# Transformer trunk with multi-branch mixer and grouped mixture-of-experts layers

A Trainium2 kernel in raw Bass, and a series of changes to it. Each change is traced through the code, then its result is given.

Each engine runs its own program in a loop over the layers. SP streams weight units into a ring of four `raw` slots, first the mixer's `units_a` and then `units_m` for each of `NPASS` expert passes. ScalarE copies a unit into a rounded high part, DVE subtracts to get the low part, and PE multiplies with three matmuls per product into PSUM banks that ScalarE and DVE read back. Routing ends in a small table `tab`, which DVE writes once per layer and which SP, ScalarE and DVE read with `value_load` to choose the group and the tile of a pass. Counting semaphores order the engines: `split_done`, `hi_done`, `unit_used` and `landed` move the ring, and named ones such as `tab_ready` and `n2_t` order single steps.

## The inputs

The reference program's inputs, by name, type and shape:

~~~text
x: float32 [1, 256, 1024]
positions: int32 [1, 256]
norm1_g: float32 [2, 1024]
w_in: float32 [2, 1024, 2304]
sgu_ln_g: float32 [2, 256]
sgu_ln_b: float32 [2, 256]
sgu_w: float32 [2, 4, 128, 128]
sgu_b: float32 [2, 4, 128]
q_norm_g: float32 [2, 64]
k_norm_g: float32 [2, 64]
sinks: float32 [2, 4]
conv3_w: float32 [2, 3, 256]
conv31_w: float32 [2, 31, 256]
conv31_b: float32 [2, 256]
cnorm_g: float32 [2, 256]
cnorm_b: float32 [2, 256]
w_branch: float32 [2, 4, 256, 1024]
w_gate: float32 [2, 1024, 4096]
b_gate: float32 [2, 4096]
w_o: float32 [2, 1024, 1024]
norm2_g: float32 [2, 1024]
w_group: float32 [2, 1024, 4]
b_group: float32 [2, 4]
w_expert: float32 [2, 1024, 16]
b_expert: float32 [2, 16]
w_e_gate: float32 [2, 16, 1024, 256]
w_e_up: float32 [2, 16, 1024, 256]
w_e_down: float32 [2, 16, 256, 1024]
~~~

## The kernel

This version passes the check below. Parts that the changes do not touch are left out, as marked.

~~~python
from contextlib import ExitStack
import numpy as np
import concourse.bass as bass
from concourse import mybir
F32 = mybir.dt.float32
F32R = mybir.dt.float32r
I32 = mybir.dt.int32
ALU = mybir.AluOpType
ACT = mybir.ActivationFunctionType
AX = mybir.AxisListType.X
P = 128
EPS = 1e-6
ROPE_THETA = 500000.0
NEG = -1.0e30
RAW = 4
PART = 4
UNIT = 2048
DMAS = 2
def trunk(nc, x_in, positions, norm1_g, w_in, sgu_ln_g, sgu_ln_b, sgu_w, sgu_b, q_norm_g, k_norm_g, sinks,
          conv3_w, conv31_w, conv31_b, cnorm_g, cnorm_b, w_branch, w_gate, b_gate, w_o,
          norm2_g, w_group, b_group, w_expert, b_expert, w_e_gate, w_e_up, w_e_down, out):
    DEPTH, D, D_IN = w_in.shape
    SEQ = x_in.shape[1]
    T = SEQ // P
    KT = D // P
    NBR, MIX = w_branch.shape[1], w_branch.shape[2]
    CT = MIX // P
    GS = sgu_w.shape[1]
    HD = q_norm_g.shape[1]
    NQ = sinks.shape[1]
    NKV = (D_IN - 7 * MIX - NQ * HD) // (2 * HD)
    NH = NQ + NKV
    ROT = HD // 4
    HALF = ROT // 2
    K3, K31 = conv3_w.shape[1], conv31_w.shape[1]
    NG = w_group.shape[2]
    NE = w_expert.shape[2]
    EPG = NE // NG
    F = w_e_gate.shape[3]
    FT = F // P
    NR = NG + NE
# ... lines 42 to 47 left out
    NA, NM = len(units_a), len(units_m)
    NPASS = NG + 1
# ... lines 50 to 52 left out
        def __init__(self, l, passes, moe):
            self.l, self.passes, self.moe = l, passes, moe
        def unit(self, n):
            return (self.l + 1) * NA + self.passes * NM + n if self.moe else self.l * NA + self.passes * NM + n
        def ring(self, n):
            return self.unit(n) + (RAW if (n == 0 and not self.moe) else 1)
        def slot(self, n, ring):
            return ((NA if self.moe else 0) + n) % ring
        def landed(self, n):
            s = self.slot(n, RAW)
            in_a = len([i for i in range(NA) if i % RAW == s])
            if self.moe:
                before = len([i for i in range(n + 1) if (NA + i) % RAW == s])
                return 16 * DMAS * ((self.l + 1) * in_a + self.passes * (NM // RAW) + before)
            before = len([i for i in range(n + 1) if i % RAW == s])
            return 16 * DMAS * (self.l * in_a + self.passes * (NM // RAW) + before)
    with ExitStack() as ctx:
        def sb(name, shape, dt=F32):
            return ctx.enter_context(nc.sbuf_tensor(name, shape, dt))
        def sem(name):
            return ctx.enter_context(nc.semaphore(name))
# ... lines 74 to 102 left out
        NROW = K31 + 3 + K3
# ... lines 104 to 117 left out
        sgsel = sb("sgsel", [GS, MIX])
        s12 = sb("s12", [16, 2])
        bsel_f = y_tmp
        bsel = sb("bsel", [16, 8, P], F32R)
        mhalf = sb("mhalf", [P, 16])
        posi = sb("posi", [P, T], I32)
        cos_sin = sb("cos_sin", [P, 2, T, HALF])
        ssq = sb("ssq", [P, T])
        rstd = sb("rstd", [P, T])
        v_mu = sb("v_mu", [P, T])
        v_ss = sb("v_ss", [P, T])
        v_rs = sb("v_rs", [P, T])
        qkss = sb("qkss", [P, T * NH])
        qkrs = sb("qkrs", [P, T * NH])
        st = sb("st", [P, 8, T, NQ])
        small = d_acc[:, :, :].rearrange("p c s -> p (c s)")
        at_small = [0]
        def take(n):
            at_small[0] += n
            return small[:, at_small[0] - n:at_small[0]]
# ... lines 138 to 180 left out
        bank = [ctx.enter_context(nc.psum_tensor(f"bank{i}", [P, 512], F32)) for i in range(8)]
# ... lines 182 to 192 left out
        def S(name):
            if name not in names:
                names[name] = sem(name)
            return names[name]
        DVE_STEPS = 156
        class Steps:
            def __init__(self, eng, s):
                self.eng, self.s, self.n = eng, s, 0
                self.base = 0
            def at(self, base):
                self.base, self.n = base, 0
            def do(self, ins):
                ins.then_inc(self.s, 1)
                self.n += 1
                self.eng.wait_ge(self.s, self.base + self.n)
            def mark(self, ins):
                ins.then_inc(self.s, 1)
                self.n += 1
                return self.n
            def upto(self, n):
                self.eng.wait_ge(self.s, self.base + n)
        block = ctx.enter_context(nc.Block())
        @block.sync
        def _(sp):
# ... lines 217 to 219 left out
            def mixer_parameters(l):
                sp.dma_start(g1[:, :], norm1_g[l].rearrange("(p c) -> p c", c=KT)).then_inc(par_a, 16)
                sp.dma_start(lng[:, :], row(sgu_ln_g, l)).then_inc(par_a, 16)
                sp.dma_start(lnb[:, :], row(sgu_ln_b, l)).then_inc(par_a, 16)
                sp.dma_start(sgw[:, :, :], sgu_w[l].rearrange("g t s -> t g s")).then_inc(par_a, 16)
                sp.dma_start(sgb[:, :], sgu_b[l]).then_inc(par_a, 16)
                sp.dma_start(qg[:, :], row(q_norm_g, l)).then_inc(par_a, 16)
                sp.dma_start(kg[:, :], row(k_norm_g, l)).then_inc(par_a, 16)
                sp.dma_start(snk[:, :], row(sinks, l)).then_inc(par_a, 16)
                r = 0
                for w, k in ((conv31_w, K31), (conv31_b, 1), (cnorm_g, 1), (cnorm_b, 1), (conv3_w, K3)):
                    src = w[l] if k > 1 else w[l].unsqueeze(0)
                    sp.dma_start(rows[r:r + k, :], src).then_inc(par_a, 16)
                    r += k
                bgv = b_gate[l].rearrange("(n c) -> n c", c=512)
                sp.dma_start(bg_raw[0:8, :], bgv).then_inc(par_a, 16)
                sp.dma_start(bg_raw[8:16, :], bgv).then_inc(par_a, 16)
            def row(w, l):
                return w[l].unsqueeze(0).to_broadcast([P, w.shape[1]])
            def router_parameters(l):
                sp.dma_start(wr[:, :, 0:NG], w_group[l].rearrange("(p c) e -> p c e", c=KT)).then_inc(par_r, 16)
                sp.dma_start(wr[:, :, NG:NR], w_expert[l].rearrange("(p c) e -> p c e", c=KT)).then_inc(par_r, 16)
                sp.dma_start(rb[0:NG, :], b_group[l].unsqueeze(1)).then_inc(par_r, 16)
                sp.dma_start(rb[NG:NR, :], b_expert[l].unsqueeze(1)).then_inc(par_r, 16)
                sp.dma_start(g2[:, :], norm2_g[l].rearrange("(p c) -> p c", c=KT)).then_inc(par_r, 16)
            def load(at, n, kind, i, h, l, e=None):
                slot = at.slot(n, RAW)
                sp.wait_ge(split_done, at.ring(n))
                dst = raw[:, slot, :]
                for j in range(DMAS):
                    if kind == "in":
                        d = dst.rearrange("p (c m) -> p c m", c=4)[:, 2 * j:2 * j + 2, :]
                        s = w_in[l].rearrange("(p c) m -> p c m", c=KT)[:, 4 * h + 2 * j:4 * h + 2 * j + 2,
                                                                       512 * i:512 * i + 512]
                    elif kind == "in_last":
                        d = dst.rearrange("p (c m) -> p c m", c=8)[:, 4 * j:4 * j + 4, :]
                        s = w_in[l].rearrange("(p c) m -> p c m", c=KT)[:, 4 * j:4 * j + 4, 512 * i:512 * i + 256]
                    elif kind == "gate":
                        d = dst.rearrange("p (c m) -> p c m", c=4)[:, 2 * j:2 * j + 2, :]
                        s = w_gate[l].rearrange("(p c) m -> p c m", c=KT)[:, 4 * h + 2 * j:4 * h + 2 * j + 2,
                                                                         512 * i:512 * i + 512]
                    elif kind == "branch":
                        d = dst[:, 1024 * j:1024 * j + 1024]
                        s = w_branch[l, i, P * j:P * j + P, :]
                    elif kind == "out":
                        d = dst[:, 1024 * j:1024 * j + 1024]
                        s = w_o[l, P * (2 * i + j):P * (2 * i + j + 1), :]
                    elif kind == "gu":
                        d = dst[:, 1024 * j:1024 * j + 1024].rearrange("p (c f) -> p c f", c=4)
                        w = (w_e_gate, w_e_up)[j]
                        s = w[l, e].rearrange("(p c) f -> p c f", c=KT)[:, 4 * h:4 * h + 4, :]
                    else:
                        d = dst[:, 1024 * j:1024 * j + 1024]
                        s = w_e_down[l, e, P * j:P * j + P, :]
                    sp.dma_start(d, s).then_inc(landed[slot], 16)
            mixer_parameters(0)
            router_parameters(0)
            with sp.Fori(0, DEPTH) as l:
                at = At(l, NPASS * l, False)
                for n, (kind, i, h) in enumerate(units_a):
                    load(at, n, kind, i, h, l)
                with sp.Fori(0, NG) as g:
                    at = At(l, NPASS * l + g, True)
                    for n, (kind, i, h) in enumerate(units_m):
                        if n == NM - 1:
                            sp.wait_ge(S("tab_ready"), l + 1)
                        load(at, n, kind, i, h, l, g * EPG + i)
                g = sp.value_load(tab[0:1, 0, NG:NG + 1], min_val=0, max_val=NG - 1)
                at = At(l, NPASS * l + NG, True)
                for n, (kind, i, h) in enumerate(units_m):
                    load(at, n, kind, i, h, l, g * EPG + i)
                nxt = (l + 1) % DEPTH
                sp.wait_ge(S("x_mid"), 4 * (l + 1))
                mixer_parameters(nxt)
                sp.wait_ge(S("g_dve"), 4 * (l + 1))
                sp.wait_ge(S("g_act"), 4 * (l + 1))
                router_parameters(nxt)
            for t in range(T):
                sp.wait_ge(S("x_out"), 4 * (DEPTH - 1) + 2 * t + 2)
                sp.dma_start(out[0, P * t:P * t + P, :], x[:, t, :]).then_inc(stored, 16)
# ... lines 300 to 303 left out
        def _(pool):
            k = [0]
            def step(ins):
                ins.then_inc(pool_consts, 1)
                k[0] += 1
                pool.wait_ge(pool_consts, k[0])
# ... lines 310 to 346 left out
            for half in range(2):
# ... lines 348 to 352 left out
                    step(g.affine_select(out=v, in_=v, compare_op=ALU.not_equal, fill=1.0, base=-off - 4 * half,
                                         pattern=[[-1, 4], [0, P]], channel_multiplier=1))
                g.memset(mhalf[:, :], -0.5).then_inc(consts, 1)
            def power(ready, n, dst, src, width, done, l):
                pool.wait_ge(S(ready), l + 1)
                g.tensor_tensor(dst, src, mhalf[:, 0:width], ALU.pow).then_inc(S(done), 1)
            pool.wait_ge(consts, 2)
            with pool.Fori(0, DEPTH) as l:
                power("n1_ms", 0, rstd[:, :], ssq[:, :], T, "n1_rs", l)
                power("v_ms", 0, v_rs[:, :], v_ss[:, :], T, "v_rs_done", l)
                power("qk_ms", 0, qkrs[:, :], qkss[:, :], T * NH, "qk_rs", l)
                power("n2_ms", 0, rstd[:, :], ssq[:, :], T, "n2_rs", l)
            pool.drain()
        @block.scalar
        def _(act):
            a = nc.scalar
            def hi(at, n):
                slot = at.slot(n, RAW)
                act.wait_ge(landed[slot], at.landed(n))
                act.wait_ge(unit_used, at.ring(n))
                a.activation(w_hi[:, at.slot(n, PART), :], raw[:, slot, :], ACT.Copy).then_inc(hi_done, 1)
            def used(at, n):
                act.wait_ge(unit_used, at.unit(n) + PART + 1)
            def sum_squares(l, n):
                for t in range(T):
                    a.activation(xn[:, t, :, :].rearrange("p k s -> p (k s)"), x[:, t, :], ACT.Square,
                                 accum_out=ssq[:, t:t + 1]).then_inc(S(n + "_ssq"), 1)
            def scale_rows(l, n, t):
                act.wait_ge(S(n + "_rs"), l + 1)
                a.activation(xn[:, t, :, :], x[:, t, :].rearrange("q (p c) -> q c p", c=KT), ACT.Identity,
                             scale=rstd[:, t:t + 1]).then_inc(S(n + "_xa"), 1)
# ... lines 384 to 386 left out
            with act.Fori(0, DEPTH) as l:
# ... lines 388 to 393 left out
                a.activation(bg_hi[:, :], bg_raw[:, :], ACT.Copy).then_inc(S("bg_hi_done"), 1)
                for k in range(KT):
                    act.wait_ge(S("n1_t"), 4 * l + k // 2 + 1)
                    a.activation(h_hi[:, k, :], bank[4 + k // 2][:, 256 * (k % 2):256 * (k % 2) + 256], ACT.Identity,
                                 scale=g1[:, k:k + 1]).then_inc(S("h_hi_done"), 1)
                for n in range(1, 6):
                    hi(at, n)
                used(at, 1)
                a.activation(u_t[:, :], bank[0][:, :], ACT.Gelu_apprx_tanh).then_inc(S("win_act"), 1)
                for t in range(T):
                    last = a.activation(v_n[:, t, :], bank[1][:, MIX * t:MIX * t + MIX], ACT.Gelu_apprx_tanh,
                                        accum_out=v_mu[:, t:t + 1])
                last.then_inc(S("win_act"), 1)
                hi(at, 6)
                hi(at, 7)
                used(at, 3)
                for t in range(T):
                    a.activation(qkv[:, t, :], bank[2 + t][:, :], ACT.Copy).then_inc(S("win_act"), 1)
                hi(at, 8)
                hi(at, 9)
                used(at, 5)
                a.activation(c_b[:, :, :].rearrange("p c s -> p (c s)"), bank[0][:, :], ACT.Copy).then_inc(S("win_act"), 1)
                a.activation(c_gate[:, :, :].rearrange("p c s -> p (c s)"), bank[1][:, :],
                             ACT.Copy).then_inc(S("win_act"), 1)
                hi(at, 10)
                hi(at, 11)
                hi(at, 12)
                used(at, 8)
                a.activation(d_sig[:, :, :].rearrange("p c s -> p (c s)"), bank[0][:, :],
                             ACT.Sigmoid).then_inc(S("win_act"), 1)
                def gate(b):
                    used(at, G0 + 2 * b + 1)
                    for t in range(T):
                        if b == 6 and t == 0:
                            act.wait_ge(S("o_done"), l + 1)
                        a.activation(gates[:, b, t, :], bank[(G0 + 2 * b + t) % 4][:, :],
                                     ACT.Sigmoid).then_inc(S("gates_done"), 1)
# ... lines 431 to 440 left out
                for t in range(T):
                    for h in range(NQ):
                        a.activation(sc[t][:, h, :], sc[t][:, h, :], ACT.Exp, bias=st[:, 1, t, h:h + 1],
                                     accum_out=st[:, 2, t, h:h + 1]).then_inc(S("exp_done"), 1)
                a.activation(st[:, 4, :, :].rearrange("p t h -> p (t h)"), st[:, 3, :, :].rearrange("p t h -> p (t h)"),
                             ACT.Exp).then_inc(S("exp_done"), 1)
# ... lines 447 to 495 left out
                for t in range(T):
                    act.wait_ge(S("x_mid"), 4 * l + 2 * t + 2)
                    a.activation(xn[:, t, :, :].rearrange("p k s -> p (k s)"), x[:, t, :], ACT.Square,
                                 accum_out=ssq[:, t:t + 1]).then_inc(S("n2_ssq"), 1)
                scale_rows(l, "n2", 0)
                for t in range(T):
# ... lines 502 to 507 left out
                for k in (0, 1, 4, 5):
                    act.wait_ge(S("n2_t"), 4 * l + k // 2 + 1)
                    a.activation(h32[:, k, :], bank[4 + k // 2][:, 256 * (k % 2):256 * (k % 2) + 256], ACT.Identity,
                                 scale=g2[:, k:k + 1]).then_inc(S("h32_act"), 1)
                act.wait_ge(S("gd_done"), l + 1)
                a.activation(r4[:, 2, :, :].rearrange("p t g -> p (t g)"), r4[:, 1, :, :].rearrange("p t g -> p (t g)"),
# ... lines 514 to 525 left out
                with act.Fori(0, NPASS) as p:
                    tile = act.value_load(tab[0:1, 1, bass.ds(p, 1)], min_val=0, max_val=NG - 1)
                    PP = NPASS * l + p
# ... lines 529 to 531 left out
                    def silu(e):
                        act.wait_ge(unit_used, at.unit((1, 3, 6, 9)[e]) + PART + 1)
                        a.activation(sil[:, e % 2, :], bank[6 + e % 2][:, 0:F], ACT.Silu).then_inc(S("sil_done"), 1)
                    def hidden(e):
                        act.wait_ge(S("hid_tp"), EPG * PP + e + 1)
                        a.activation(hd_hi[:, e % 2, :, :].rearrange("p f s -> p (f s)"), bank[6 + e % 2][:, 0:F],
                                     ACT.Copy).then_inc(S("hd_hi_done"), 1)
# ... lines 539 to 560 left out
        def _(dve):
            v = nc.vector
            step = Steps(dve, dve_step)
            def lo(at, n):
                slot, part = at.slot(n, RAW), at.slot(n, PART)
                dve.wait_ge(hi_done, at.unit(n) + 1)
                v.tensor_tensor(w_lo[:, part, :], raw[:, slot, :], w_hi[:, part, :].bitcast(F32),
                                ALU.subtract).then_inc(split_done, 1)
            def bc(ap, shape, axis):
                return ap.unsqueeze(axis).to_broadcast(shape)
            v.memset(dpad[:, :, 0:K31 - 1], 0.0).then_inc(split_done, RAW)
# ... lines 572 to 601 left out
            for i in range(3):
                step.do(v.tensor_copy(tab_f[:, i, 0:NG], widx[:, 1, :]))
            v.memset(y_tmp[:, 0:1], 0.0).then_inc(S("x_ready"), 1)
            n_first = step.n
            def rstd_input(l, n):
                dve.wait_ge(S(n + "_ssq"), T * (l + 1))
                v.tensor_scalar(ssq[:, :], ssq[:, :], 1.0 / D, EPS, ALU.mult, ALU.add).then_inc(S(n + "_ms"), 1)
            def scale_rows(l, n, t):
                dve.wait_ge(S(n + "_rs"), l + 1)
                v.tensor_scalar(xn[:, t, :, :], x[:, t, :].rearrange("q (p c) -> q c p", c=KT), rstd[:, t:t + 1], None,
                                ALU.mult).then_inc(S(n + "_xd"), 1)
            with dve.Fori(0, DEPTH) as l:
# ... lines 614 to 622 left out
                for k in range(KT):
                    dve.wait_ge(S("h_hi_done"), KT * l + 2 * (k // 2) + 2)
                    v.scalar_tensor_tensor(out=h_lo[:, k, :], in0=bank[4 + k // 2][:, 256 * (k % 2):256 * (k % 2) + 256],
                                           scalar=g1[:, k:k + 1], in1=h_hi[:, k, :].bitcast(F32),
                                           op0=ALU.mult, op1=ALU.subtract).then_inc(S("h_lo_done"), 1)
                lo(at, 1)
                lo(at, 2)
                dve.wait_ge(S("sgw_tp"), l + 1)
                v.tensor_tensor(sgw_t[:, :, :], bank[4][:, :].rearrange("p (g t) -> p g t", g=GS),
                                bc(upto[:, :], [P, GS, P], 1), ALU.mult).then_inc(S("sgw_done"), 1)
                dve.wait_ge(S("cols_tp"), l + 1)
                v.tensor_copy(cols[:, :, :], bank[5][:, 0:CT * NROW].rearrange("p (c r) -> p c r", c=CT)).then_inc(S("cols_done"), 1)
                lo(at, 3)
                lo(at, 4)
                lo(at, 5)
                dve.wait_ge(S("win_act"), 7 * l + 2)
                step.do(v.tensor_scalar(v_mu[:, :], v_mu[:, :], -1.0 / MIX, None, ALU.mult))
                for t in range(T):
                    step.do(v.tensor_scalar(v_n[:, t, :], v_n[:, t, :], v_mu[:, t:t + 1], None, ALU.add))
                v_sq = y_tmp[:, :].rearrange("p (t c) -> p t c", t=T)
                step.do(v.tensor_tensor(v_sq, v_n[:, :, :], v_n[:, :, :], ALU.mult))
                step.do(v.tensor_reduce(v_ss[:, :], v_sq, AX, ALU.add))
                v.tensor_scalar(v_ss[:, :], v_ss[:, :], 1.0 / MIX, EPS, ALU.mult, ALU.add).then_inc(S("v_ms"), 1)
                lo(at, 6)
                dve.wait_ge(S("v_rs_done"), l + 1)
                for t in range(T):
                    step.do(v.scalar_tensor_tensor(out=v_n[:, t, :], in0=v_n[:, t, :], scalar=v_rs[:, t:t + 1],
                                                   in1=lng[:, :], op0=ALU.mult, op1=ALU.mult))
                v.tensor_tensor(v_n[:, :, :], v_n[:, :, :], bc(lnb[:, :], [P, T, MIX], 1), ALU.add).then_inc(S("vn_done"), 1)
                lo(at, 7)
                dve.wait_ge(S("win_act"), 7 * l + 4)
                qkin = qkv[:, :, 0:NH * HD].rearrange("p t (h d) -> p t h d", h=NH)
                step.do(v.tensor_tensor(qk[:, :, :, :], qkin, qkin, ALU.mult))
                step.do(v.tensor_reduce(qkss[:, :], qk[:, :, :, :].rearrange("p t h d -> p (t h) d"), AX, ALU.add))
                v.tensor_scalar(qkss[:, :], qkss[:, :], 1.0 / HD, EPS, ALU.mult, ALU.add).then_inc(S("qk_ms"), 1)
                lo(at, 8)
                lo(at, 9)
# ... lines 660 to 680 left out
                used(7)
                dve.wait_ge(S("win_act"), 7 * l + 6)
                v.tensor_tensor(bx[:, :, K3 - 1:], bank[2][:, :].rearrange("p (c s) -> p c s", c=CT), c_b[:, :, :],
                                ALU.mult).then_inc(S("win_dve"), 1)
                lo(at, 11)
                lo(at, 12)
                dve.wait_ge(S("win_act"), 7 * l + 7)
                v.tensor_tensor(dpad[:, :, K31 - 1:], bank[3][:, :].rearrange("p (c s) -> p c s", c=CT), d_sig[:, :, :],
                                ALU.mult).then_inc(S("win_dve"), 1)
# ... lines 690 to 735 left out
                step.do(v.tensor_tensor(st[:, 3, :, :], bc(snk[:, :], [P, T, NQ], 1), st[:, 0, :, :], ALU.subtract))
                v.tensor_scalar(st[:, 1, :, :], st[:, 0, :, :], -1.0, None, ALU.mult).then_inc(S("mx_done"), 1)
                lo(at, 15)
                lo(at, 16)
# ... lines 740 to 745 left out
                for t in range(T):
                    v.tensor_tensor(sc[t], sc[t], bc(st[:, 5, t, :], [P, NQ, (t + 1) * P], 2), ALU.mult).then_inc(S("p_done"), 1)
                lo(at, 17)
                taps(4, 9)
# ... lines 750 to 756 left out
                for i, (src, n) in enumerate(((u_t[:, :], 0), (yc_out, 2))):
                    dve.wait_ge(S("y_hi_done"), 4 * l + i + 1)
                    v.tensor_tensor(y_lo[:, n, :], src, y_hi[:, n, :].bitcast(F32), ALU.subtract).then_inc(S("y_lo_done"), 1)
                taps(24, 28)
                lo(at, 22)
                taps(28, K31)
                dve.wait_ge(S("y_hi_done"), 4 * l + 3)
                v.tensor_tensor(y_lo[:, 1, :], bank[6][:, :], y_hi[:, 1, :].bitcast(F32), ALU.subtract).then_inc(S("y_lo_done"), 1)
                lo(at, 23)
                step.upto(step.n)
# ... lines 767 to 771 left out
                dve.wait_ge(S("dvar_done"), l + 1)
                v.tensor_scalar(dn[0], bank[5][:, 0:SEQ], 1.0 / MIX, EPS, ALU.mult, ALU.add).then_inc(S("dv_done"), 1)
                dve.wait_ge(S("dr0_done"), l + 1)
                step.do(v.tensor_tensor(dn[2], dn[1], dn[1], ALU.mult))
                step.do(v.tensor_tensor(dn[2], dn[2], dn[0], ALU.mult))
                step.do(v.tensor_scalar(dn[2], dn[2], -0.5, 1.5, ALU.mult, ALU.add))
                step.do(v.tensor_tensor(dn[1], dn[1], dn[2], ALU.mult))
                v.tensor_tensor(d_acc[:, :, :], d_acc[:, :, :], bc(dn[1], [P, CT, SEQ], 1), ALU.mult).then_inc(S("dx_done"), 1)
                lo(at, 25)
                lo(at, 26)
                dve.wait_ge(S("y_hi_done"), 4 * (l + 1))
                v.tensor_tensor(y_lo[:, 3, :], d_sig[:, :, :].rearrange("p c s -> p (c s)"), y_hi[:, 3, :].bitcast(F32),
                                ALU.subtract).then_inc(S("y_lo_done"), 1)
                lo(at, 27)
                lo(at, 28)
# ... lines 787 to 819 left out
                for q in range(4):
                    dve.wait_ge(S("m_hi_done"), 4 * l + q + 1)
                    v.tensor_tensor(h_lo[:, 2 * q:2 * q + 2, :].rearrange("p k s -> p (k s)"), bank[q][:, :],
                                    h_hi[:, 2 * q:2 * q + 2, :].rearrange("p k s -> p (k s)").bitcast(F32),
                                    ALU.subtract).then_inc(S("m_lo_done"), 1)
                lo(at, 32)
                used(NA - 1)
                for i in range(4):
                    xs = x[:, i // 2, 512 * (i % 2):512 * (i % 2) + 512]
                    v.tensor_tensor(xs, bank[4 + i][:, :], xs, ALU.add).then_inc(S("x_mid"), 1)
                rstd_input(l, "n2")
                scale_rows(l, "n2", 1)
                for t in range(T):
                    dve.wait_ge(S("xt_hi_done"), T * l + t + 1)
                    v.tensor_tensor(xt_lo[:, t, :, :], xn[:, t, :, :], xt_hi[:, t, :, :].bitcast(F32),
                                    ALU.subtract).then_inc(S("xt_lo_done"), 1)
                dve.wait_ge(par_r, 16 * 5 * (l + 1))
                for k in (2, 3, 6, 7):
                    dve.wait_ge(S("n2_t"), 4 * l + k // 2 + 1)
                    v.tensor_scalar(h32[:, k, :], bank[4 + k // 2][:, 256 * (k % 2):256 * (k % 2) + 256], g2[:, k:k + 1], None,
                                    ALU.mult).then_inc(S("h32_dve"), 1)
                dve.wait_ge(S("lt_done"), l + 1)
                v.tensor_scalar(lt[:, :], bank[0][0:NR, 0:SEQ], rb[:, 0:1], None, ALU.add).then_inc(S("lt_sb"), 1)
                dve.wait_ge(S("lg_tp"), l + 1)
                step.do(v.tensor_copy(lg[:, :, :], bank[1][:, 0:T * NR].rearrange("p (t r) -> p t r", t=T)))
                gl = lg[:, :, 0:NG]
                el = lg[:, :, NG:NR].rearrange("p t (g e) -> p t g e", g=NG)
                b4 = lambda ap: bc(ap, [P, T, NG], 2)
                wi = lambda i: bc(widx[:, i, :], [P, T, NG], 1)
                def first_max(dst, val, m, i):
                    step.do(v.tensor_reduce(m, val, AX, ALU.max))
                    step.do(v.tensor_tensor(dst, val, b4(m), ALU.is_equal))
                    step.do(v.tensor_tensor(dst, dst, wi(0), ALU.mult))
                    step.do(v.tensor_reduce(r1[:, i, :], dst, AX, ALU.max))
                    step.do(v.tensor_tensor(dst, dst, b4(r1[:, i, :]), ALU.is_equal))
                goh, gm = r4[:, 0], r1[:, 0]
                first_max(goh, gl, gm, 1)
                v.tensor_tensor(r4[:, 1], gl, b4(gm), ALU.subtract).then_inc(S("gd_done"), 1)
                v.tensor_copy(r4[:, 3], goh).then_inc(S("goh_done"), 1)
                step.do(v.tensor_tensor(pr, el, bc(goh, [P, T, NG, EPG], 3), ALU.mult))
# ... lines 860 to 863 left out
                first_max(oh2, e2, r1[:, 5], 6)
                v.tensor_tensor(r1[:, 7, :], r1[:, 5, :], r1[:, 3, :], ALU.subtract).then_inc(S("dm_done"), 1)
                dve.wait_ge(S("ge_done"), l + 1)
                step.do(v.tensor_reduce(r1[:, 9, :], r4[:, 2], AX, ALU.add))
# ... lines 868 to 886 left out
                for t in range(T):
                    v.tensor_scalar(sel[:, t, :], iota[:, :], r1[:, 17, t:t + 1], None, ALU.is_equal).then_inc(S("sel_done"), 1)
                for t in range(T):
                    v.tensor_scalar(diag[:, t, :], ident[:, :], r1[:, 17, t:t + 1], None, ALU.mult).then_inc(S("diag_done"), 1)
                dve.wait_ge(S("x2_done"), l + 1)
                step.do(v.tensor_scalar(r1[:, 18, :], r1[:, 8, :], 1.0, None, ALU.add))
# ... lines 893 to 899 left out
                step.do(v.tensor_tensor(cmf[:, :, 4:8], r4[:, 9], b4(ov), ALU.mult))
                v.tensor_tensor(cmf[:, :, 0:4], r4[:, 9], cmf[:, :, 4:8], ALU.subtract).then_inc(S("cmf_done"), 1)
                dve.wait_ge(S("cm_hi_done"), l + 1)
                v.tensor_tensor(cmr[:, :, 8:16], cmf[:, :, :], cmr[:, :, 0:8].bitcast(F32), ALU.subtract).then_inc(S("cm_lo_done"), 1)
                step.do(v.tensor_scalar(cnt[:, 1, :], cnt[:, 0, :], float(P), None, ALU.is_gt))
                step.do(v.tensor_tensor(cnt[:, 2, :], cnt[:, 1, :], widx[:, 1, :], ALU.mult))
# ... lines 906 to 908 left out
                step.do(v.tensor_scalar(tab_f[:, 2, NG:NG + 1], tab_f[:, 1, NG:NG + 1], float(NG), None, ALU.add))
                v.tensor_copy(tab[:, :, :], tab_f[:, :, :]).then_inc(S("tab_ready"), 1)
                dve.wait_ge(S("posb_done"), l + 1)
                step.do(v.tensor_copy(posb[:, :], bank[3][:, 0:SEQ]))
                dve.wait_ge(S("cw_done"), l + 1)
                step.do(v.tensor_copy(cwf[:, :, :], bank[0][:, 0:NG * 16].rearrange("p (g n) -> p g n", g=NG)))
                step.do(v.tensor_tensor(cwt[:, :, :].rearrange("p (m g) e -> p g m e", m=2),
                                        cwf[:, :, 0:8].rearrange("p g (m e) -> p g m e", m=2),
                                        cwf[:, :, 8:16].rearrange("p g (m e) -> p g m e", m=2), ALU.add))
                for k in range(1, KT, 2):
                    if k == KT - 1:
                        dve.wait_ge(S("tab_ready"), l + 1)
                    dve.wait_ge(S("g_tp"), KT * l + k + 1)
                    v.tensor_scalar(xg[:, k, :], bank[4 + k % 4][:, :], g2[:, k:k + 1], None, ALU.mult).then_inc(S("g_dve"), 1)
                assert step.n == DVE_STEPS, ("dve steps of a layer", step.n)
                with dve.Fori(0, NPASS) as p:
                    PP = NPASS * l + p
                    tile = dve.value_load(tab[0:1, 1, bass.ds(p, 1)], min_val=0, max_val=NG - 1)
                    cw = dve.value_load(tab[0:1, 2, bass.ds(p, 1)], min_val=0, max_val=2 * NG - 1)
                    at = At(l, PP, True)
                    dve.wait_ge(S("gp_hi"), PP + 1)
                    v.tensor_tensor(g_lo[:, :, :], xg[:, :, bass.ds(tile * P, P)], g_hi[:, :, :].bitcast(F32),
                                    ALU.subtract).then_inc(S("gp_lo"), 1)
                    cwf2 = cwt.rearrange("p q e -> p (q e)")
                    def hidden(e):
                        dve.wait_ge(S("sil_done"), EPG * PP + e + 1)
                        v.scalar_tensor_tensor(out=hid[:, e % 2, :], in0=sil[:, e % 2, :],
                                               scalar=cwf2[:, bass.ds(cw * EPG + e, 1)], in1=bank[6 + e % 2][:, F:2 * F],
                                               op0=ALU.mult, op1=ALU.mult).then_inc(S("hid_done"), 1)
                    def hidden_lo(e):
                        dve.wait_ge(S("hd_hi_done"), EPG * PP + e + 1)
                        v.tensor_tensor(hd_lo[:, e % 2, :, :].rearrange("p f s -> p (f s)"), bank[6 + e % 2][:, 0:F],
                                        hd_hi[:, e % 2, :, :].rearrange("p f s -> p (f s)").bitcast(F32),
                                        ALU.subtract).then_inc(S("hd_lo_done"), 1)
                    for n in range(0, 4):
                        lo(at, n)
# ... lines 945 to 959 left out
                    hidden_lo(3)
                    v.tensor_scalar(sel_t, posb[:, :], icol[:, bass.ds(tile, 1)], None, ALU.is_equal).then_inc(S("selt_done"), 1)
                    for h in range(2):
                        dve.wait_ge(S("z_hi_done"), 2 * PP + h + 1)
                        v.tensor_tensor(z_lo[:, 512 * h:512 * h + 512], bank[4 + h][:, :],
                                        z_hi[:, 512 * h:512 * h + 512].bitcast(F32), ALU.subtract).then_inc(S("z_lo_done"), 1)
                dve.wait_ge(S("scattered"), NPASS * (l + 1))
                for i in range(4):
                    xs = x[:, i // 2, 512 * (i % 2):512 * (i % 2) + 512]
                    v.tensor_tensor(xs, bank[i][:, :], xs, ALU.add).then_inc(S("x_out"), 1)
                dve.wait_ge(S("x_out"), 4 * (l + 1))
                v.memset(y_tmp[:, 0:1], 0.0).then_inc(S("x_ready"), 1)
        @block.tensor
        def _(pe):
            mm = nc.tensor.matmul
            tp = nc.tensor.transpose
            def ready(at, n):
                pe.wait_ge(split_done, at.unit(n) + RAW + 1)
            def three(ps, a2, b2, first, last, shared=False):
                mm(ps, a2[0], b2[0], start=first, stop=False, skip_group_check=shared)
                mm(ps, a2[1], b2[0], start=False, stop=False, skip_group_check=shared)
                return mm(ps, a2[0], b2[1], start=False, stop=last, skip_group_check=shared)
            def parts(at, n, shape, **kw):
                s = at.slot(n, PART)
                return [w[:, s, :].rearrange(shape, **kw) for w in (w_hi, w_lo)]
            def both(pair, *ix):
                return [w[(slice(None),) + ix] for w in pair]
            H = [h_hi, h_lo]
            pe.wait_ge(consts, 2)
            with pe.Fori(0, DEPTH) as l:
# ... lines 990 to 1005 left out
                last.then_inc(S("cols_tp"), 1)
                def tokens(job, b2, k, t, first, last, col=0, n=512, shared=False):
                    return three(bank[job][:, col:col + n], both(H, k, slice(P * t, P * t + P)), b2, first, last, shared)
                def channels(job, wp, k, kk, f, first, last):
                    fb = f % 2
                    return three(bank[job][:, 256 * fb:256 * fb + 256], both(wp, kk, slice(P * f, P * f + P)),
                                 both(H, k), first and fb == 0, last, True)
                for b in range(4):
                    for h in range(2):
                        n = 2 * b + h
                        if h == 0 and b >= 2:
                            pe.wait_ge(S("win_act"), 7 * l + 2 * (b - 1))
                        ready(at, n)
                        wp = parts(at, n, "p (c m) -> p c m", c=4)
# ... lines 1020 to 1074 left out
                def score(ps, h, tq, tk):
                    r = slice(HD * (h // 2), HD * (h // 2) + HD)
                    return mm(ps, qk_t[r, tq, P * (h % 2):P * (h % 2) + P], qk_t[r, tk, 2 * P:3 * P], start=True, stop=True)
# ... lines 1078 to 1135 left out
                Y = [y_hi, y_lo]
# ... lines 1137 to 1179 left out
                        last.then_inc(S("n2_t"), 1)
                pe.wait_ge(par_r, 16 * 5 * (l + 1))
                pe.wait_ge(S("h32_act"), 4 * (l + 1))
                pe.wait_ge(S("h32_dve"), 4 * (l + 1))
                for k in range(KT):
                    last = mm(bank[0][0:NR, 0:SEQ], wr[:, k, :], h32[:, k, :], start=k == 0, stop=k == KT - 1)
                last.then_inc(S("lt_done"), 1)
                pe.wait_ge(S("lt_sb"), l + 1)
                for t in range(T):
                    last = mm(bank[1][:, NR * t:NR * t + NR], lt[:, P * t:P * t + P], ident[0:NR, 0:NR], start=True, stop=True)
                last.then_inc(S("lg_tp"), 1)
                pe.wait_ge(S("goh_done"), l + 1)
                mm(bank[2][:, 0:NG], below[:, :], r4[:, 3, 0, :], start=True, stop=True)
                mm(bank[2][:, NG:2 * NG], below[:, :], r4[:, 3, 1, :], start=True, stop=False)
                mm(bank[2][:, NG:2 * NG], ones[:, :], r4[:, 3, 0, :], start=False, stop=True)
                mm(bank[2][:, 2 * NG:3 * NG], ones[:, :], r4[:, 3, 0, :], start=True, stop=False)
                mm(bank[2][:, 2 * NG:3 * NG], ones[:, :], r4[:, 3, 1, :], start=False, stop=True).then_inc(S("rank_done"), 1)
                pe.wait_ge(S("sel_done"), T * (l + 1))
                pe.wait_ge(S("xt_lo_done"), T * (l + 1))
# ... lines 1199 to 1220 left out
                with pe.Fori(0, NPASS) as p:
                    PP = NPASS * l + p
                    at = At(l, PP, True)
                    pe.wait_ge(S("gp_lo"), PP + 1)
                    G = [g_hi, g_lo]
                    HD_ = [hd_hi, hd_lo]
                    def gate_up(e, h, n):
                        ready(at, n)
                        wp = parts(at, n, "p (w c f) -> p w c f", w=2, c=4)
                        for c in range(4):
                            k = 4 * h + c
                            last = three(bank[6 + e % 2][:, :].rearrange("p (w f) -> p w f", w=2), both(G, k),
                                         [w[:, :, c, :] for w in wp], k == 0, k == KT - 1)
                        last.then_inc(unit_used, 1)
                    def hidden_tp(e):
                        pe.wait_ge(S("hid_done"), EPG * PP + e + 1)
                        for f in range(FT):
                            last = tp(bank[6 + e % 2][:, P * f:P * f + P], hid[:, e % 2, P * f:P * f + P], ident[:, :])
                        last.then_inc(S("hid_tp"), 1)
                    def down(e, n):
                        ready(at, n)
                        pe.wait_ge(S("hd_lo_done"), EPG * PP + e + 1)
                        wp = parts(at, n, "p (c m) -> p c m", c=FT)
                        for h in range(2):
                            for f in range(FT):
                                last = three(bank[4 + h][:, :], both(HD_, e % 2, f), both(wp, f, slice(512 * h, 512 * h + 512)),
                                             e == 0 and f == 0, e == EPG - 1 and f == FT - 1)
                        last.then_inc(unit_used, 1)
# ... lines 1249 to 1272 left out
_INS = ['x', 'positions', 'norm1_g', 'w_in', 'sgu_ln_g', 'sgu_ln_b', 'sgu_w', 'sgu_b', 'q_norm_g', 'k_norm_g', 'sinks',
        'conv3_w', 'conv31_w', 'conv31_b', 'cnorm_g', 'cnorm_b', 'w_branch', 'w_gate', 'b_gate', 'w_o',
        'norm2_g', 'w_group', 'b_group', 'w_expert', 'b_expert', 'w_e_gate', 'w_e_up', 'w_e_down']
def kernel(**inputs):
# ... lines 1277 to 1280 left out
    for name in _INS:
        a = np.ascontiguousarray(inputs[name])
        arrays[f"in_{name}"] = a
        args.append(nc.dram_tensor(f"in_{name}", a.shape, mybir.dt.from_np(a.dtype), kind="ExternalInput").ap())
    args.append(nc.dram_tensor("out_x", inputs["x"].shape, F32, kind="ExternalOutput").ap())
# ... lines 1286 to 1289 left out
~~~

## The check

Each version is built for the chip and then run in the instruction-level simulator with its race detector on. The run must end, and the outputs must be finite and agree with the reference within bounds. A version can fail by a data race (a PSUM bank conflict among them), a semaphore race, a deadlock, NaN or inf, wrong values, a read of memory that it has not written, or a refusal by the build. The simulator fills memory that was never written with NaN and refuses most reads of bytes that still belong to an earlier tile.

## Change 1, to the kernel above

~~~diff
--- before.py
+++ after.py
@@ -242,9 +242,11 @@
                 sp.dma_start(rb[0:NG, :], b_group[l].unsqueeze(1)).then_inc(par_r, 16)
                 sp.dma_start(rb[NG:NR, :], b_expert[l].unsqueeze(1)).then_inc(par_r, 16)
                 sp.dma_start(g2[:, :], norm2_g[l].rearrange("(p c) -> p c", c=KT)).then_inc(par_r, 16)
-            def load(at, n, kind, i, h, l, e=None):
+            def load(at, n, kind, i, h, l, e=None, table=False):
                 slot = at.slot(n, RAW)
                 sp.wait_ge(split_done, at.ring(n))
+                if table:
+                    sp.wait_ge(S("tab_ready"), l + 1)
                 dst = raw[:, slot, :]
                 for j in range(DMAS):
                     if kind == "in":
@@ -281,9 +283,7 @@
                 with sp.Fori(0, NG) as g:
                     at = At(l, NPASS * l + g, True)
                     for n, (kind, i, h) in enumerate(units_m):
-                        if n == NM - 1:
-                            sp.wait_ge(S("tab_ready"), l + 1)
-                        load(at, n, kind, i, h, l, g * EPG + i)
+                        load(at, n, kind, i, h, l, g * EPG + i, table=n == NM - 1)
                 g = sp.value_load(tab[0:1, 0, NG:NG + 1], min_val=0, max_val=NG - 1)
                 at = At(l, NPASS * l + NG, True)
                 for n, (kind, i, h) in enumerate(units_m):
@@ -916,10 +916,9 @@
                                         cwf[:, :, 0:8].rearrange("p g (m e) -> p g m e", m=2),
                                         cwf[:, :, 8:16].rearrange("p g (m e) -> p g m e", m=2), ALU.add))
                 for k in range(1, KT, 2):
-                    if k == KT - 1:
-                        dve.wait_ge(S("tab_ready"), l + 1)
                     dve.wait_ge(S("g_tp"), KT * l + k + 1)
                     v.tensor_scalar(xg[:, k, :], bank[4 + k % 4][:, :], g2[:, k:k + 1], None, ALU.mult).then_inc(S("g_dve"), 1)
+                dve.wait_ge(S("tab_ready"), l + 1)
                 assert step.n == DVE_STEPS, ("dve steps of a layer", step.n)
                 with dve.Fori(0, NPASS) as p:
                     PP = NPASS * l + p
~~~

SP's wait on `tab_ready` moves inside `load`, behind the `split_done` wait and under a `table` flag, and DVE's own wait moves from before the last `xg` operation to after that loop. Two things are to be checked: whether every engine's `value_load` of `tab` is ordered after the copy that writes it, and whether DVE can reach `tab_ready` without the load that SP holds back.

`tab` is written once per layer by `v.tensor_copy(tab[:, :, :], tab_f[:, :, :])`, which raises `tab_ready` to `l + 1`. DVE's wait for that value now stands after the `xg` loop and still ahead of `with dve.Fori(0, NPASS) as p`, where `tile` and `cw` are read. SP passes `table=n == NM - 1` in each trip of the group loop, so it has waited for `l + 1` before the `value_load` behind that loop. ScalarE's lines are unchanged, and those just ahead of its read are left out. The moved waits still put SP's and DVE's reads after the copy.

The held load is the last unit of a group pass; `silu` names unit 9, so its index is at least 9. For expert units `ring` is `unit + 1`, and `split_done` starts at `RAW`, which is 4, so pass unit 4 already waits for the split of pass unit 0. DVE's `lo(at, n)` for that unit stands inside its pass loop, behind the copy. SP therefore reaches the flagged wait only after `tab_ready` has risen, and the copy does not need the held load. The last `xg` operation does not touch `tab` and keeps its `g_tp` wait.

Verdict: it passes the check.

Result: the version passed the check.

## Change 2, on top of change 1

This one passes the check and is taken as given; a later change starts from it.

~~~diff
--- before.py
+++ after.py
@@ -916,9 +916,10 @@
                                         cwf[:, :, 0:8].rearrange("p g (m e) -> p g m e", m=2),
                                         cwf[:, :, 8:16].rearrange("p g (m e) -> p g m e", m=2), ALU.add))
                 for k in range(1, KT, 2):
+                    if k == KT - 1:
+                        dve.wait_ge(S("tab_ready"), l + 1)
                     dve.wait_ge(S("g_tp"), KT * l + k + 1)
                     v.tensor_scalar(xg[:, k, :], bank[4 + k % 4][:, :], g2[:, k:k + 1], None, ALU.mult).then_inc(S("g_dve"), 1)
-                dve.wait_ge(S("tab_ready"), l + 1)
                 assert step.n == DVE_STEPS, ("dve steps of a layer", step.n)
                 with dve.Fori(0, NPASS) as p:
                     PP = NPASS * l + p
~~~

## Change 3, to the kernel above

~~~diff
--- before.py
+++ after.py
@@ -124,8 +124,8 @@
         cos_sin = sb("cos_sin", [P, 2, T, HALF])
         ssq = sb("ssq", [P, T])
         rstd = sb("rstd", [P, T])
-        v_mu = sb("v_mu", [P, T])
-        v_ss = sb("v_ss", [P, T])
+        bnst = sb("bnst", [P, T, 6])
+        bnag = sb("bnag", [P, T, 2])
         v_rs = sb("v_rs", [P, T])
         qkss = sb("qkss", [P, T * NH])
         qkrs = sb("qkrs", [P, T * NH])
@@ -278,16 +278,12 @@
                 at = At(l, NPASS * l, False)
                 for n, (kind, i, h) in enumerate(units_a):
                     load(at, n, kind, i, h, l)
-                with sp.Fori(0, NG) as g:
-                    at = At(l, NPASS * l + g, True)
+                sp.wait_ge(S("tab_ready"), l + 1)
+                with sp.Fori(0, NPASS) as p:
+                    g = sp.value_load(tab[0:1, 0, bass.ds(p, 1)], min_val=0, max_val=NG - 1)
+                    at = At(l, NPASS * l + p, True)
                     for n, (kind, i, h) in enumerate(units_m):
-                        if n == NM - 1:
-                            sp.wait_ge(S("tab_ready"), l + 1)
                         load(at, n, kind, i, h, l, g * EPG + i)
-                g = sp.value_load(tab[0:1, 0, NG:NG + 1], min_val=0, max_val=NG - 1)
-                at = At(l, NPASS * l + NG, True)
-                for n, (kind, i, h) in enumerate(units_m):
-                    load(at, n, kind, i, h, l, g * EPG + i)
                 nxt = (l + 1) % DEPTH
                 sp.wait_ge(S("x_mid"), 4 * (l + 1))
                 mixer_parameters(nxt)
@@ -359,7 +355,7 @@
             pool.wait_ge(consts, 2)
             with pool.Fori(0, DEPTH) as l:
                 power("n1_ms", 0, rstd[:, :], ssq[:, :], T, "n1_rs", l)
-                power("v_ms", 0, v_rs[:, :], v_ss[:, :], T, "v_rs_done", l)
+                power("v_ms", 0, v_rs[:, :], bnag[:, :, 1], T, "v_rs_done", l)
                 power("qk_ms", 0, qkrs[:, :], qkss[:, :], T * NH, "qk_rs", l)
                 power("n2_ms", 0, rstd[:, :], ssq[:, :], T, "n2_rs", l)
             pool.drain()
@@ -400,10 +396,8 @@
                     hi(at, n)
                 used(at, 1)
                 a.activation(u_t[:, :], bank[0][:, :], ACT.Gelu_apprx_tanh).then_inc(S("win_act"), 1)
-                for t in range(T):
-                    last = a.activation(v_n[:, t, :], bank[1][:, MIX * t:MIX * t + MIX], ACT.Gelu_apprx_tanh,
-                                        accum_out=v_mu[:, t:t + 1])
-                last.then_inc(S("win_act"), 1)
+                a.activation(v_n[:, :, :].rearrange("p t c -> p (t c)"), bank[1][:, :],
+                             ACT.Gelu_apprx_tanh).then_inc(S("win_act"), 1)
                 hi(at, 6)
                 hi(at, 7)
                 used(at, 3)
@@ -636,18 +630,16 @@
                 lo(at, 4)
                 lo(at, 5)
                 dve.wait_ge(S("win_act"), 7 * l + 2)
-                step.do(v.tensor_scalar(v_mu[:, :], v_mu[:, :], -1.0 / MIX, None, ALU.mult))
-                for t in range(T):
-                    step.do(v.tensor_scalar(v_n[:, t, :], v_n[:, t, :], v_mu[:, t:t + 1], None, ALU.add))
-                v_sq = y_tmp[:, :].rearrange("p (t c) -> p t c", t=T)
-                step.do(v.tensor_tensor(v_sq, v_n[:, :, :], v_n[:, :, :], ALU.mult))
-                step.do(v.tensor_reduce(v_ss[:, :], v_sq, AX, ALU.add))
-                v.tensor_scalar(v_ss[:, :], v_ss[:, :], 1.0 / MIX, EPS, ALU.mult, ALU.add).then_inc(S("v_ms"), 1)
+                for t in range(T):
+                    step.do(v.bn_stats(bnst[:, t, :], v_n[:, t, :]))
+                    step.do(v.bn_aggr(bnag[:, t, :], bnst[:, t, :]))
+                v.tensor_scalar(bnag[:, :, 1], bnag[:, :, 1], EPS, None, ALU.add).then_inc(S("v_ms"), 1)
                 lo(at, 6)
                 dve.wait_ge(S("v_rs_done"), l + 1)
                 for t in range(T):
-                    step.do(v.scalar_tensor_tensor(out=v_n[:, t, :], in0=v_n[:, t, :], scalar=v_rs[:, t:t + 1],
-                                                   in1=lng[:, :], op0=ALU.mult, op1=ALU.mult))
+                    step.do(v.tensor_scalar(v_n[:, t, :], v_n[:, t, :], bnag[:, t, 0:1], v_rs[:, t:t + 1],
+                                            ALU.subtract, ALU.mult))
+                step.do(v.tensor_tensor(v_n[:, :, :], v_n[:, :, :], bc(lng[:, :], [P, T, MIX], 1), ALU.mult))
                 v.tensor_tensor(v_n[:, :, :], v_n[:, :, :], bc(lnb[:, :], [P, T, MIX], 1), ALU.add).then_inc(S("vn_done"), 1)
                 lo(at, 7)
                 dve.wait_ge(S("win_act"), 7 * l + 4)
@@ -834,9 +826,9 @@
                     v.tensor_tensor(xt_lo[:, t, :, :], xn[:, t, :, :], xt_hi[:, t, :, :].bitcast(F32),
                                     ALU.subtract).then_inc(S("xt_lo_done"), 1)
                 dve.wait_ge(par_r, 16 * 5 * (l + 1))
-                for k in (2, 3, 6, 7):
+                for k in range(1, KT, 2):
                     dve.wait_ge(S("n2_t"), 4 * l + k // 2 + 1)
-                    v.tensor_scalar(h32[:, k, :], bank[4 + k // 2][:, 256 * (k % 2):256 * (k % 2) + 256], g2[:, k:k + 1], None,
+                    v.tensor_scalar(h32[:, k, :], bank[4 + k // 2][:, 256:512], g2[:, k:k + 1], None,
                                     ALU.mult).then_inc(S("h32_dve"), 1)
                 dve.wait_ge(S("lt_done"), l + 1)
                 v.tensor_scalar(lt[:, :], bank[0][0:NR, 0:SEQ], rb[:, 0:1], None, ALU.add).then_inc(S("lt_sb"), 1)
@@ -916,10 +908,9 @@
                                         cwf[:, :, 0:8].rearrange("p g (m e) -> p g m e", m=2),
                                         cwf[:, :, 8:16].rearrange("p g (m e) -> p g m e", m=2), ALU.add))
                 for k in range(1, KT, 2):
-                    if k == KT - 1:
-                        dve.wait_ge(S("tab_ready"), l + 1)
                     dve.wait_ge(S("g_tp"), KT * l + k + 1)
                     v.tensor_scalar(xg[:, k, :], bank[4 + k % 4][:, :], g2[:, k:k + 1], None, ALU.mult).then_inc(S("g_dve"), 1)
+                dve.wait_ge(S("tab_ready"), l + 1)
                 assert step.n == DVE_STEPS, ("dve steps of a layer", step.n)
                 with dve.Fori(0, NPASS) as p:
                     PP = NPASS * l + p
@@ -1186,7 +1177,7 @@
                 last.then_inc(S("lt_done"), 1)
                 pe.wait_ge(S("lt_sb"), l + 1)
                 for t in range(T):
-                    last = mm(bank[1][:, NR * t:NR * t + NR], lt[:, P * t:P * t + P], ident[0:NR, 0:NR], start=True, stop=True)
+                    last = tp(bank[1][:, NR * t:NR * t + NR], lt[:, P * t:P * t + P], ident[0:NR, 0:NR])
                 last.then_inc(S("lg_tp"), 1)
                 pe.wait_ge(S("goh_done"), l + 1)
                 mm(bank[2][:, 0:NG], below[:, :], r4[:, 3, 0, :], start=True, stop=True)
~~~

Expert loads now read `tab` on every pass, `v_n` is normalised through `bn_stats` and `bn_aggr`, DVE's `h32` loop takes odd `k`, and the `lg` transposes use `tp`. Two things are to be checked: whether DVE can signal `tab_ready` before any expert unit is loaded, and whether the ScalarE and DVE loops together write each `h32[:, k, :]` exactly once before PE reads it.

DVE's copy into `tab` stands before `with dve.Fori(0, NPASS) as p`, and its splits of expert units stand inside that loop, after `at = At(l, PP, True)`. SP has issued all of `units_a` and the layer's parameters before it waits for `tab_ready`. The early wait therefore closes no circle.

ScalarE's loop is unchanged: `for k in (0, 1, 4, 5)` reads `bank[4 + k // 2]`, which is banks 4, 4, 6 and 6. DVE's loop now takes 1, 3, 5 and 7, which is banks 4, 5, 6 and 7. For k = 1 both engines wait for `n2_t` at `4 * l + 1` and then read columns 256 to 511 of bank 4 on all 128 partitions. One increment releases both, and DVE's loop does not wait on `h32_act`. The Trainium skill's page "PSUM — Partial Sum Buffer" forbids two engines in one bank and quadrant at once, reads included, so this is a race.

The loops also write `h32[:, 1, :]` and `h32[:, 5, :]` twice and skip k = 2 and 6. PE would still count four increments from each engine, but its reads come after all eight, so the clash on bank 4 is met first.

Verdict: it fails with a data race.

Result: the version failed with a data race.

~~~text
PsumBankConflict: PSUM bank conflict (core 0): DVE READ(bank4) and the earlier Activation READ(bank4) both use PSUM bank 4, partitions 0-31, and nothing orders them: the earlier instruction is Activation instruction #103 and engine DVE is only synchronized with Activation instructions through #101. Two engines may not access one 2048-byte PSUM bank within the same 32-partition quadrant at the same time, reads included and whether or not their bytes overlap (here partitions 0-127 on Activation and 0-127 on DVE): the bank is one single-ported RAM per partition and the hardware does not arbitrate. On trn2 the NEFF runs to completion and NRT reports TRAINIUM_NC_ERROR_TYPE_PSUM_COLLISION (NRT_EXEC_COMPLETED_WITH_ERR, code 1004), a colliding read can return corrupted data and a colliding Activation or DVE write is mostly dropped; measured for every pairing of a PE write, an Activation read or write and a DVE read or write in one block, clean across quadrants and across banks. Order the two with a semaphore wait, or put them on different banks. (neuron-cc's scheduler fences such pairs, in a pass concourse does not run; Tile serializes the accesses to each PSUM bank.)
[cut]
~~~

## Change 4, on top of change 2

~~~diff
--- before.py
+++ after.py
@@ -280,14 +280,12 @@
                 at = At(l, NPASS * l, False)
                 for n, (kind, i, h) in enumerate(units_a):
                     load(at, n, kind, i, h, l)
-                with sp.Fori(0, NG) as g:
-                    at = At(l, NPASS * l + g, True)
+                sp.wait_ge(S("tab_ready"), l + 1)
+                with sp.Fori(0, NPASS) as p:
+                    g = sp.value_load(tab[0:1, 0, bass.ds(p, 1)], min_val=0, max_val=NG - 1)
+                    at = At(l, NPASS * l + p, True)
                     for n, (kind, i, h) in enumerate(units_m):
-                        load(at, n, kind, i, h, l, g * EPG + i, table=n == NM - 1)
-                g = sp.value_load(tab[0:1, 0, NG:NG + 1], min_val=0, max_val=NG - 1)
-                at = At(l, NPASS * l + NG, True)
-                for n, (kind, i, h) in enumerate(units_m):
-                    load(at, n, kind, i, h, l, g * EPG + i)
+                        load(at, n, kind, i, h, l, g * EPG + i)
                 nxt = (l + 1) % DEPTH
                 sp.wait_ge(S("x_mid"), 4 * (l + 1))
                 mixer_parameters(nxt)
~~~

SP now waits on `tab_ready` before any expert load and runs one loop over all `NPASS` passes, reading each group from `tab`, in place of a group loop plus a separate last pass. Two things are to be checked: whether every engine can reach `tab_ready` without an expert unit loaded, and whether each `value_load` of `tab` is finished before DVE rewrites `tab` in the next layer.

Before the new wait SP has issued every unit of `units_a`. The layer's parameters are out too: `router_parameters` runs once ahead of the loop and once at each layer's end, five DMAs of 16, matching `16 * 5 * (l + 1)`. DVE's copy into `tab` precedes its pass loop. The printed expert work, DVE's `lo(at, n)`, PE's `ready(at, n)` and ScalarE's `silu`, sits inside `Fori(0, NPASS)` loops. The copy can run while no expert unit is in `raw`.

SP's `g` addresses the DMAs of its pass through `g * EPG + i`, so the read is finished before they are issued. Each DMA raises `landed[slot]`, `hi` waits for that, and `lo` waits for `hi_done` at `at.unit(n) + 1`. DVE must split the units of the last pass before it reaches the next layer's copy. ScalarE's read stands ahead of its `hidden`, for which DVE's `hidden_lo(3)` waits. DVE's own values address operands of the same pass. The first `NG` columns of all three rows of `tab_f` come from `widx[:, 1, :]`, so weights and `tile` name the same group.

Verdict: it passes the check.

Result: the version passed the check.
